# A change to a kernel

A Trainium2 kernel in Tile. Each change is traced through the code before it is run; then its result is given, and at the end why.

## The inputs

From the reference program:

~~~python
D_MODEL = 1024
BATCH = 1
SEQ = 256
DEPTH = 2
PLE_DIM = 256
N_HEADS = 16
HEAD_DIM = 64
ATT_DIM = N_HEADS * HEAD_DIM
NSA_KV_HEADS = 4
NSA_KV_DIM = NSA_KV_HEADS * HEAD_DIM
CMP_BLOCK = 32
CMP_STRIDE = 16
CMP_HIDDEN = 256
SEL_BLOCK = 64
SEL_TOPN = 16
WINDOW = 512
NSA_Q_BLOCK = 64
NSA_PROJ = ATT_DIM + 6 * NSA_KV_DIM + 3 * N_HEADS
MOBA_KV_HEADS = 4
MOBA_KV_DIM = MOBA_KV_HEADS * HEAD_DIM
MOBA_BLOCK = 256
MOBA_TOPK = 3
MOBA_Q_BLOCK = 16
N_GROUPS = 4
EXPERTS_PER_GROUP = 8
N_EXPERTS = N_GROUPS * EXPERTS_PER_GROUP
TOPK_IN_GROUP = 2
D_EXPERT = 128
NORM_EPS = 1e-6
FORCED_SCORE = 1e9
DEPTH_2 = 1
D_MIX = D_MODEL
D_POOL = D_MIX // 2
D_ATTN = D_MIX - D_POOL
POOL_WINDOWS = (2, 4, 8, 16)
N_POOL_GROUPS = len(POOL_WINDOWS)
POOL_GROUP_DIM = D_POOL // N_POOL_GROUPS
N_HEADS_2 = D_ATTN // HEAD_DIM
DILATION_PAIRS = ((128, 1), (512, 4), (2048, 16))
Q_BLOCK = 128
D_PROJ_IN = D_POOL + 3 * D_ATTN
D_FF = 2816
N_MOD = 9
EPS = 1e-6
_drawn_inputs = setup_inputs
def setup_inputs(seed=0):
    out = dict(first_inputs(seed))
    for name, value in second_inputs(seed + 1).items():
        if name != "x":
            out[name + "_2"] = value
    return out
def setup_inputs(seed=0):
    import zlib
    import numpy as np
    out = dict(_drawn_inputs(seed))
    spreads = {}
    factors = {'ln_ple': 2.721,
     'a_ck_pos': 4.009,
     'k_norm_shared': 3.111,
     'b_q_norm': 2.934,
     'moe_b_expert': 3.181,
     'b_ada_2': 4.014,
     'g_ffn1_2': 8.0,
     'g_mix_2': 6.733,
     'pool_scale_2': 8.0,
     'g_ffn2_2': 8.0}
    for name, (base, spread) in spreads.items():
        noise = np.random.default_rng([zlib.crc32(name.encode()), seed]).standard_normal(out[name].shape)
        drawn = base * np.exp(spread * noise) if base else spread * noise
        out[name] = jnp.asarray(drawn.astype(out[name].dtype))
    for name, factor in factors.items():
        out[name] = (out[name] * factor).astype(out[name].dtype)
    return out
~~~

## The kernel

This version passes the check below. Parts that the changes do not touch are left out, as marked.

~~~python
from contextlib import ExitStack
import numpy as np
import concourse.bass as bass
import concourse.tile as tile
from concourse import mybir
F32 = mybir.dt.float32
F32R = mybir.dt.float32r
BF16 = mybir.dt.bfloat16
I32 = mybir.dt.int32
AF = mybir.ActivationFunctionType
OP = mybir.AluOpType
AX = mybir.AxisListType
P = 128
T = 256
D = 1024
KT = 8
EPS = 1e-6
BIG = 1e30
CAP = 32
FF_GROUPS = [4, 4, 4, 4, 4, 2]
Z_WIDTHS = [512, 512, 304, 256, 512, 512]
class Packed:
    def __init__(self):
        self.at, self.n, self.parts = {}, 0, []
    def add(self, name, a):
        a = np.ascontiguousarray(a, dtype=np.float32).reshape(P, -1)
        self.at[name] = (self.n, a.shape[1])
        self.n += a.shape[1]
        self.parts.append(a)
    def array(self):
        return np.ascontiguousarray(np.concatenate(self.parts, axis=1))
def shape_constants():
    c, m = Packed(), Packed()
    q = np.arange(P)[:, None]
    dist = P + q - np.arange(T)[None]
    c.add("ident", np.eye(P))
    c.add("ones", np.ones((P, 1)))
    c.add("dist", np.where(dist >= 0, -dist, -BIG))
    n = np.arange(32)[None]
    t = np.arange(T).reshape(2, P)
    d_c = t[:, :, None] - (16 * n[None] + 31)
    d_c = np.where((d_c >= 0) & (n[None] < 15), -d_c, -BIG)
    c.add("dist_c", d_c.transpose(1, 0, 2))
    c.add("valid", (t >= 31).astype(np.float32).T)
    c.add("iota", np.tile(np.arange(256)[None], (P, 1)))
    slopes = (2.0 ** (-8.0 * np.arange(1, 17) / 16)).astype(np.float32)
    c.add("slope", np.tile(slopes[None], (P, 1)))
    half = (np.arange(P) // 64)[:, None]
    inv = (np.float64(0.125) / slopes).astype(np.float32)
    c.add("qsc", inv[2 * np.arange(8)[None] + half])
    slopes2 = (2.0 ** (-np.arange(1.0, 9.0))).astype(np.float32)
    inv2 = (0.125 / slopes2).astype(np.float32)
    c.add("qsc2", inv2[2 * np.arange(4)[None] + half])
    mult = ((dist <= 128).astype(np.float32) + (dist % 4 == 0) + (dist % 16 == 0)) * (dist >= 0)
    m.add("dist2", np.where(mult > 0, -dist, -BIG))
    m.add("mult", mult)
    t0 = np.arange(T)
    band = np.zeros((T, 4, T), np.float32)
    for g, w in enumerate((2, 4, 8, 16)):
        gap = t0[None] - t0[:, None]
        b = ((gap >= 0) & (gap < w)) / np.minimum(t0[None] + 1, w)
        band[:, g] = b - np.eye(T)
    m.add("tri", (q < np.arange(P)[None]).astype(np.float32))
    m.add("band", np.concatenate([band[:P].reshape(P, -1), band[P:, :, P:].reshape(P, -1)], axis=1))
    return c, m, slopes, slopes2
def columns(v):
    return np.asarray(v, np.float32).reshape(KT, P).T
def moving_units(w, widths, step=4):
    out, n0 = [], 0
    for width in widths:
        for k0 in range(0, w.shape[0] // P, step):
            b = w[k0 * P:(k0 + step) * P, n0:n0 + width].reshape(-1, P, width)
            out.append(np.ascontiguousarray(b.transpose(1, 0, 2)).ravel())
        n0 += width
    return np.concatenate(out)
def ffn_units(wg, wu, wd):
    out, f = [], 0
    for n in FF_GROUPS:
        for w in (wg, wu):
            out.append(moving_units(w[:, f * P:(f + n) * P], [n * P]))
        out.append(moving_units(wd[f * P:(f + n) * P], [D], 2))
        f += n
    return np.concatenate(out)
def lay_out(inp):
    a = {k: np.asarray(v) for k, v in inp.items()}
    c, m, _, _ = shape_constants()
    s = Packed()
    for name, v in (("ln_mix0", a["ln_mix"][0]), ("ln_mix1", a["ln_mix"][1]), ("kv_norm", a["kv_norm"]),
                    ("ln_ple0", a["ln_ple"][0]), ("ln_ple1", a["ln_ple"][1]), ("g_ffn1", a["g_ffn1_2"][0]),
                    ("g_mix", a["g_mix_2"][0]), ("ln_ffn0", a["ln_ffn"][0]),
                    ("ln_ffn1", a["ln_ffn"][1]), ("g_ffn2", a["g_ffn2_2"][0]), ("c", a["c_2"][0])):
        s.add(name, columns(v))
    s.add("b_ada", np.concatenate([columns(v) for v in a["b_ada_2"][0].reshape(9, D)], axis=1))
    def twice(v):
        return np.concatenate([v, v])[:, None]
    s.add("a_q_norm", twice(a["a_q_norm"][0]))
    for i in range(3):
        s.add(f"a_k_norm{i}", twice(a["a_k_norm"][0, i]))
    s.add("k_norm_shared", twice(a["k_norm_shared"]))
    s.add("b_q_norm", twice(a["b_q_norm"][0]))
    s.add("pool_scale", a["pool_scale_2"][0].reshape(4, P).T)
    s.add("pos", np.concatenate([a[n][0].reshape(16, P).T for n in ("a_ck_pos", "a_cv_pos")], axis=1))
    s.add("w2", np.concatenate([a[n][0].reshape(2, P, 64).transpose(1, 0, 2).reshape(P, 128)
                                for n in ("a_ck_w2", "a_cv_w2")], axis=1))
    for i in range(2):
        r = np.concatenate([a["moe_w_group"][i], np.zeros((D, 4), np.float32), a["moe_w_expert"][i]], axis=1)
        s.add(f"router{i}", r.reshape(KT, P, 40).transpose(1, 0, 2))
    rows = a["g_final_2"][None]
    bias = np.concatenate([a["moe_b_group"], np.full((2, 4), -BIG, np.float32), a["moe_b_expert"]], axis=1)
    w_in = a["a_w_in"][0]
    cols = np.r_[1024:2304, 2560:2608, 2304:2560, 0:1024]
    gu = np.stack([a["moe_w_gate"], a["moe_w_up"]], axis=2).reshape(16, 4, 2, 4, 2, P, P)
    gu = gu.transpose(0, 3, 5, 4, 1, 2, 6).reshape(16, 4, P, 2, 4, 256)
    dn = a["moe_w_down"].reshape(32, 2, P, 2, 512).transpose(0, 3, 2, 1, 4)
    w_in2 = a["w_in_2"][0]
    arrays = {
        "x": a["x"][0], "consts": c.array(), "mixc": m.array(), "small": s.array(), "rows": rows, "bias": bias,
        "w_a_in": moving_units(np.ascontiguousarray(w_in[:, cols]), Z_WIDTHS),
        "w_cmp": np.concatenate([moving_units(a[n][0], [256], 8) for n in ("a_ck_w1", "a_cv_w1")]),
        "w_a_out": moving_units(a["a_w_out"][0], [512, 512]),
        "w_kv": moving_units(a["w_kv_shared"], [512]),
        "w_b_q": moving_units(a["b_w_q"][0], [512, 512]),
        "w_b_out": moving_units(a["b_w_out"][0], [512, 512]),
        "moe_gu": np.ascontiguousarray(gu), "moe_dn": np.ascontiguousarray(dn),
        "w_gate": np.concatenate([moving_units(a["ple_w_gate"][i], [512, 512]) for i in range(2)]),
        "w_proj": np.concatenate([moving_units(a["ple_w_proj"][i], [D], 2) for i in range(2)]),
        "w_ada": moving_units(a["w_ada_2"][0], [512] * 18),
        "ffn1": ffn_units(a["w1_gate_2"][0], a["w1_up_2"][0], a["w1_down_2"][0]),
        "ffn2": ffn_units(a["w2_gate_2"][0], a["w2_up_2"][0], a["w2_down_2"][0]),
        "w_m_in": moving_units(w_in2, [512] * 4),
        "w_pool": np.ascontiguousarray(a["w_pool_2"][0].transpose(1, 0, 2)).reshape(P, 512),
        "w_m_out": moving_units(a["w_out_2"][0], [512, 512]),
        "pT": np.ascontiguousarray(a["p"][:, 0].transpose(0, 2, 1)).reshape(2, 2, P, T),
        "b_ada": np.ascontiguousarray(a["b_ada_2"][0]),
    }
    return arrays, c.at, m.at, s.at
class Block:
    def __init__(self, ctx, tc, A, out, c_at, m_at, s_at, dbg=None):
        self.tc, self.nc, self.A, self.out = tc, tc.nc, A, out
        self.c_at, self.m_at, self.s_at, self.dbg = c_at, m_at, s_at, dbg or {}
        pool = lambda name, bufs, **kw: ctx.enter_context(tc.tile_pool(name=name, bufs=bufs, **kw))
        self.cp = pool("const", 1)
        self.ep = pool("e", 6)
        self.raw = pool("raw", 8)
        self.split_p = pool("split", 4)
        self.w4p = pool("w4", 5)
        self.pp_p = pool("p", 2)
        self.wk = pool("work", 2)
        self.st = pool("stat", 2)
        self.pa = pool("pa", 4, space=bass.MemoryType.PSUM)
        self.pb = pool("pb", 4, space=bass.MemoryType.PSUM)
        self.dram = pool("dram", 2, space=bass.MemoryType.DRAM)
        self.flip = 0
    def dump(self, name, ap):
        if name in self.dbg:
            self.nc.gpsimd.dma_start(self.dbg[name], ap)
    def e(self, shape, dtype=F32):
        t = self.ep.tile(shape, dtype, tag="e", name="e")
        return t
    def w4(self, shape, dtype=F32):
        t = self.w4p.tile(shape, dtype, tag="w4", name="w4")
        return t
    def stat(self, shape, tag, dtype=F32, bufs=None):
        t = self.st.tile(shape, dtype, tag=tag, name=tag, bufs=bufs)
        return t
    def psa(self, shape):
        t = self.pa.tile(shape, F32, tag="a", name="a")
        return t
    def psb(self, shape):
        t = self.pb.tile(shape, F32, tag="b", name="b")
        return t
    def c(self, name, lo=0, hi=None):
        o, n = self.c_at[name]
        return self.consts[:, o + lo:o + (n if hi is None else hi)]
    def s(self, name, lo=0, hi=None):
        o, n = self.s_at[name]
        return self.small[:, o + lo:o + (n if hi is None else hi)]
    def copy(self, out, in_, scale=None):
        self.flip ^= 1
        if scale is not None and self.flip:
            self.nc.scalar.activation(out, in_, AF.Identity, scale=scale)
        elif scale is not None:
            self.nc.vector.tensor_scalar(out, in_, scale, None, op0=OP.mult)
        elif self.flip:
            self.nc.scalar.activation(out, in_, AF.Copy)
        else:
            self.nc.vector.tensor_copy(out, in_)
    def unit(self, name, off, n):
        src = self.A[name]
        r = self.raw.tile([P, 2048], F32, tag="raw", name="raw")
        self.nc.sync.dma_start(r[:, :n], bass.AP(tensor=src.tensor, offset=src.offset + off, ap=[[n, P], [1, n]]))
        return r
    def halves(self, raw, n, k):
        nc = self.nc
        m = n // 2
        for i in range(2):
            hi = self.split_p.tile([P, 1024], F32R, tag="hi", name="hi")
            lo = self.split_p.tile([P, 1024], F32R, tag="lo", name="lo")
            nc.scalar.activation(hi[:, :m], raw[:, i * m:(i + 1) * m], AF.Copy)
            nc.vector.tensor_tensor(lo[:, :m], raw[:, i * m:(i + 1) * m], hi[:, :m], op=OP.subtract)
            yield (i * (k // 2), hi[:, :m].rearrange("p (k n) -> p k n", k=k // 2),
                   lo[:, :m].rearrange("p (k n) -> p k n", k=k // 2))
    def parts(self, hi, lo, src, engine=None):
        self.nc.scalar.activation(hi, src, AF.Copy)
        (engine or self.nc.vector).tensor_tensor(lo, src, hi, op=OP.subtract)
    def mm3(self, out, l, r, start, stop, **kw):
        mm = self.nc.tensor.matmul
        mm(out, l[0], r[0], start=start, stop=False, **kw)
        mm(out, l[0], r[1], start=False, stop=False, **kw)
        mm(out, l[1], r[0], start=False, stop=stop, **kw)
    def rsqrt(self, y, v, n):
        nc = self.nc
        cols = v.shape[-1]
        h = self.stat([P, cols], "nh", bufs=1)
        q = self.stat([P, cols], "nq", bufs=1)
        guess = 0x5F3759DF + ((n.bit_length() // 2) << 23)
        nc.vector.tensor_scalar(y.bitcast(I32), v.bitcast(I32), -0.5, float(guess), op0=OP.mult, op1=OP.add)
        nc.vector.tensor_scalar(h, v, -0.5 / n, None, op0=OP.mult)
        for _ in range(3):
            nc.vector.tensor_tensor(q, y, y, op=OP.mult)
            nc.vector.tensor_tensor(q, q, h, op=OP.mult)
            nc.vector.scalar_tensor_tensor(y, q, 1.5, y, op0=OP.add, op1=OP.mult)
    def rstd(self):
        nc = self.nc
        ss = self.stat([P, 2, 2], "ss")
        for half in range(2):
            for t in range(2):
                junk = self.w4([P, 512])
                nc.scalar.activation(junk, self.h[:, t, half * 512:(half + 1) * 512], AF.Square,
                                     accum_out=ss[:, t, half:half + 1])
        v = self.stat([P, 2], "ssv")
        nc.vector.scalar_tensor_tensor(v, ss[:, :, 0], D * EPS, ss[:, :, 1], op0=OP.add, op1=OP.add)
        r = self.stat([P, 2], "rstd")
        self.rsqrt(r, v, D)
        return r
    def transposed(self, src, k):
        ps = self.psb([P, 2, T])
        for j in range(2):
            for t in range(2):
                self.nc.tensor.transpose(ps[:, j, t * P:(t + 1) * P], src[:, t, (2 * k + j) * P:(2 * k + j + 1) * P],
                                         self.ident)
        return ps
    def gained_T(self, gains):
        nc = self.nc
        outs = [(self.e([P, KT, T], F32R), self.e([P, KT, T], F32R)) for _ in gains]
        for k in range(KT // 2):
            ps = self.transposed(self.h, k)
            for g, (hi, lo) in zip(gains, outs):
                for j in range(2):
                    kk = 2 * k + j
                    nc.scalar.activation(hi[:, kk], ps[:, j], AF.Identity, scale=g[:, kk:kk + 1])
                    nc.vector.scalar_tensor_tensor(lo[:, kk], ps[:, j], g[:, kk:kk + 1], hi[:, kk],
                                                   op0=OP.mult, op1=OP.subtract)
        return outs
    def modulated_T(self, gain, shift, fill):
# ... lines 256 to 258 left out
        hi, lo = self.e([P, KT, T], F32R), self.e([P, KT, T], F32R)
        ps = [self.transposed(self.h, k) for k in range(2)]
# ... lines 261 to 263 left out
        rb = self.wk.tile([P, T], F32, tag="xn", name="rbc", bufs=4)
        nc.vector.tensor_copy(rb, pr)
        for k in range(KT // 2):
            if k >= 2:
                ps.append(self.transposed(self.h, k))
            for j in range(2):
                kk = 2 * k + j
                f = self.wk.tile([P, T], F32, tag="xn", name="xn", bufs=4)
# ... lines 272 to 274 left out
        return hi, lo
    def dense(self, x, name, widths, put, off=0, K=KT):
        for ci, w in enumerate(widths):
            ps = [self.psa([P, 512]) for _ in range(2)]
            for u in range(K // 4):
                raw = self.unit(name, off, 4 * w)
                off += 4 * P * w
                for k0, hi, lo in self.halves(raw, 4 * w, 4):
                    for kk in range(2):
                        k = 4 * u + k0 + kk
                        for t in range(2):
                            sl = slice(t * P, (t + 1) * P)
                            self.mm3(ps[t][:, :w], (x[0][:, k, sl], x[1][:, k, sl]), (hi[:, kk], lo[:, kk]),
                                     k == 0, k == K - 1)
            for t in range(2):
                put(ci, t, ps[t][:, :w])
        return off
    def dense_T(self, x, name, n, put, off):
        ps = [self.psb([P, 2, T]) for _ in range(2)]
        for u in range(2):
            raw = self.unit(name, off, 4 * n * P)
            off += 4 * P * n * P
            for k0, hi, lo in self.halves(raw, 4 * n * P, 4):
                for f in range(n):
                    for kk in range(2):
# ... lines 300 to 303 left out
        for i in range((n + 1) // 2):
            put(i, ps[i])
        return off
    def add_h(self, ci, t, ps):
        sl = slice(ci * 512, ci * 512 + 512)
        self.nc.vector.tensor_tensor(self.h[:, t, sl], self.h[:, t, sl], ps, op=OP.add)
    def head_rstd(self, src, n, tag):
        nc = self.nc
        v = self.stat([P, 2 * n], tag + "v", bufs=1)
        for t in range(2):
            sq = self.w4([P, n, 64])
            nc.scalar.activation(sq, src[t], AF.Square)
            nc.vector.tensor_reduce(v[:, t * n:(t + 1) * n], sq, axis=AX.X, op=OP.add)
        nc.vector.tensor_scalar(v, v, 64 * EPS, None, op0=OP.add)
        r = self.stat([P, 2 * n], tag + "r", bufs=1)
        self.rsqrt(r, v, 64)
        return r
    def q_gain(self, gain, sc):
        qg = self.stat([P, 8], "qg")
        self.nc.vector.tensor_scalar(qg, sc, gain, None, op0=OP.mult)
        return qg
    def q_T(self, QT, c, q, qg):
        nc = self.nc
        heads = [q[:, t].rearrange("p (h d) -> p h d", d=64) for t in range(2)]
        r = self.head_rstd(heads, 8, "qn")
        for t in range(2):
            nc.vector.tensor_tensor(heads[t], heads[t], r[:, t * 8:(t + 1) * 8, None].to_broadcast([P, 8, 64]),
                                    op=OP.mult)
        for k in range(2):
            ps = self.transposed(q, k)
            for j in range(2):
                i = 4 * c + 2 * k + j
                if j:
                    nc.scalar.activation(QT[:, i], ps[:, j], AF.Identity, scale=qg[:, i:i + 1])
                else:
                    nc.vector.tensor_scalar(QT[:, i], ps[:, j], qg[:, i:i + 1], None, op0=OP.mult)
    def k_T(self, br, k, gain):
        nc = self.nc
        heads = [k[:, t].rearrange("p (g d) -> p g d", d=64) for t in range(2)]
        r = self.head_rstd(heads, 4, "kn")
        kd = self.w4([P, 2, 4, 2, 64])
        for t in range(2):
            for hf in range(2):
                nc.vector.tensor_tensor(kd[:, t, :, hf], heads[t], r[:, 4 * t:4 * t + 4, None].to_broadcast([P, 4, 64]),
                                        op=OP.mult)
        kdf = kd.rearrange("p t g h d -> p t (g h d)")
        for i in range(2):
            self.put_k(4 * br + 2 * i, self.transposed(kdf, i), gain)
    def keys(self):
        kb = self.raw.tile([P, 4, 2, T], F32, tag="raw", name="kb")
        for hf in range(2):
            self.nc.gpsimd.memset(kb[64 * hf:64 * hf + 64, :, 1 - hf], 0.0)
        return kb
    def put_k(self, idx, ps, gain):
        nc = self.nc
        for hf, eng in ((0, "s"), (1, "v")):
            sl = slice(64 * hf, 64 * hf + 64)
            dst = self.KB[idx // 4][sl, idx % 4:idx % 4 + 2, hf, :]
            if gain is None:
                self.copy(dst, ps[sl])
            elif eng == "s":
                nc.scalar.activation(dst, ps[sl], AF.Identity, scale=gain[sl])
            else:
                nc.vector.tensor_scalar(dst, ps[sl], gain[sl], None, op0=OP.mult)
    def softmax_T(self, j, kb, QT, slopes, dist, mult, gate):
        nc = self.nc
        s0 = self.psa([P, 2, P])
        nc.tensor.matmul(s0, QT[:, j, 0:P], kb[:, :, 0:P], start=True, stop=True)
        s1 = self.psa([P, 2, T])
        nc.tensor.matmul(s1, QT[:, j, P:T], kb, start=True, stop=True)
        m = self.stat([P, 4], "m")
        p = self.pp_p.tile([P, 6 * P], F32, tag="p", name="p")
        p0, p1 = p[:, 0:2 * P].rearrange("p (h k) -> p h k", h=2), p[:, 2 * P:].rearrange("p (h k) -> p h k", h=2)
        blocks = [(p0[:, 0], s0[:, 0], P, 2 * P), (p0[:, 1], s0[:, 1], P, 2 * P),
                  (p1[:, 0], s1[:, 0], 0, 2 * P), (p1[:, 1], s1[:, 1], 0, 2 * P)]
        for i, (p, s, a, b) in enumerate(blocks):
            nc.vector.tensor_tensor_reduce(out=p, in0=s, in1=dist[:, a:b], scale=-float(slopes[2 * j + i % 2]),
                                           scalar=3e38, op0=OP.add, op1=OP.min, accum_out=m[:, i:i + 1])
        den = self.stat([P, 4], "den")
        for i, (p, s, a, b) in enumerate(blocks):
            if mult is None:
                nc.scalar.activation(p, p, AF.Exp, bias=m[:, i:i + 1], scale=-1.0, accum_out=den[:, i:i + 1])
            else:
                nc.scalar.activation(p, p, AF.Exp, bias=m[:, i:i + 1], scale=-1.0)
                nc.vector.tensor_tensor_reduce(out=p, in0=p, in1=mult[:, a:b], scale=1.0, scalar=0.0,
                                               op0=OP.mult, op1=OP.add, accum_out=den[:, i:i + 1])
        w = self.stat([P, 4], "w")
        nc.vector.tensor_scalar(den, den, 1e-30, None, op0=OP.max)
        nc.vector.reciprocal(w, den)
        if gate is not None:
            nc.vector.tensor_tensor(w.rearrange("p (t h) -> p t h", t=2), w.rearrange("p (t h) -> p t h", t=2),
                                    gate, op=OP.mult)
        for i, (p, s, a, b) in enumerate(blocks):
            nc.vector.tensor_scalar(p, p, w[:, i:i + 1], None, op0=OP.mult)
        pT = self.pp_p.tile([P, 2, 3 * P], F32, tag="pT", name="pT")
        for hh in range(2):
            ps = self.psb([P, 3 * P])
            nc.tensor.transpose(ps[:, 0:P], p0[:, hh], self.ident)
            nc.tensor.transpose(ps[:, P:2 * P], p1[:, hh, 0:P], self.ident)
            nc.tensor.transpose(ps[:, 2 * P:], p1[:, hh, P:T], self.ident)
            nc.scalar.activation(pT[:, hh], ps, AF.Copy)
        return pT
    def attend(self, oT, pT, v, start, stop):
        mm = self.nc.tensor.matmul
        for hh in range(2):
            mm(oT[64 * hh:64 * hh + 64, :], v(0, hh), pT[:, hh, 0:T], start=start, stop=False)
        for hh in range(2):
            mm(oT[64 * hh:64 * hh + 64, P:T], v(1, hh), pT[:, hh, T:], start=False, stop=stop)
    def compress(self, two):
# ... lines 413 to 416 left out
        for i in range(2):
            kv = self.w4([P, 4, T])
            for gg in range(2):
                ps = self.psb([P, 2, T])
# ... lines 421 to 433 left out
            for u in range(2):
                raw = self.unit("w_cmp", (2 * i + u) * P * 2048, 2048)
                for cc in range(8):
                    cp = 8 * u + cc
                    nc.tensor.matmul(hid[64 * i:64 * i + 64], blk[:, i, cp], raw[:, cc * 256:(cc + 1) * 256],
                                     start=(cp == 0), stop=(cp == 15))
        x2 = self.wk.tile([P, T], F32, tag="xn", name="x2", bufs=4)
# ... lines 441 to 445 left out
        ps = self.psb([P, 2, P])
        for f in range(2):
            nc.tensor.transpose(ps[:, f], x2[:, f * P:(f + 1) * P], self.ident)
        hk = self.w4([P, 2, 4, 32])
        hv = self.w4([P, 2, 4, 4, 32])
        nc.gpsimd.memset(hk, 0.0)
        nc.gpsimd.memset(hv, 0.0)
# ... lines 453 to 467 left out
        nc.scalar.activation(self.VC, pv, AF.Copy)
        junk = self.w4([P, 64])
        ss = self.stat([P, 1], "kcs")
        nc.scalar.activation(junk, pk, AF.Square, accum_out=ss)
        nc.vector.tensor_scalar(ss, ss, 64 * EPS, None, op0=OP.add)
        r = self.stat([P, 1], "kcr")
        self.rsqrt(r, ss, 64)
        kd = self.wk.tile([P, 2, 64], F32, tag="xn", name="kd", bufs=4)
        for hf in range(2):
            nc.vector.tensor_scalar(kd[:, hf], pk, r, None, op0=OP.mult)
        ps = self.psb([P, 4, 32])
        nc.tensor.transpose(ps.rearrange("p g n -> p (g n)"), kd.rearrange("p h d -> p (h d)"), self.ident)
        for hf in range(2):
            sl = slice(64 * hf, 64 * hf + 64)
            nc.vector.tensor_scalar(self.KC[sl, :, hf], ps[sl], self.s("a_k_norm0")[sl], None, op0=OP.mult)
    def compressed_softmax(self, c, QT, gates, PC):
        nc = self.nc
        pT = self.psb([P, 2, T])
        full = [P, 8, 32]
        for t in range(2):
            s = self.psa(full)
            for j in range(4):
                nc.tensor.matmul(s[:, 2 * j:2 * j + 2], QT[:, 4 * c + j, t * P:(t + 1) * P], self.KC[:, (4 * c + j) // 2],
                                 start=True, stop=True)
            p = self.wk.tile(full, F32, tag="xn", name="pc", bufs=4)
            nc.vector.tensor_tensor(p, s, self.c("dist_c", 32 * t, 32 * t + 32)[:, None, :].to_broadcast(full), op=OP.add)
            m = self.stat([P, 8], "mc")
            nc.vector.tensor_reduce(m, p, axis=AX.X, op=OP.max)
            nc.vector.tensor_tensor(p, p, m[:, :, None].to_broadcast(full), op=OP.subtract)
            nc.vector.tensor_tensor(p, p, self.c("slope", 8 * c, 8 * c + 8)[:, :, None].to_broadcast(full), op=OP.mult)
            nc.scalar.activation(p, p, AF.Exp)
            den = self.stat([P, 8], "denc")
            nc.vector.tensor_reduce(den, p, axis=AX.X, op=OP.add)
            nc.vector.tensor_scalar(den, den, 1e-30, None, op0=OP.max)
            w = self.stat([P, 8], "wc")
            nc.vector.reciprocal(w, den)
            nc.vector.scalar_tensor_tensor(w, w, self.c("valid", t, t + 1), gates[:, t, 8 * c:8 * c + 8, 0],
                                           op0=OP.mult, op1=OP.mult)
            nc.vector.tensor_tensor(p, p, w[:, :, None].to_broadcast(full), op=OP.mult)
            for g in range(2):
                nc.tensor.transpose(pT[:, g, t * P:(t + 1) * P], p[:, 4 * g:4 * g + 4].rearrange("p r n -> p (r n)"),
                                    self.ident)
        self.copy(PC[:, 2 * c:2 * c + 2], pT)
    def nsa(self):
        nc = self.nc
        x, = self.gained_T([self.s("ln_mix0")])
        r = self.rstd()
        off = 0
        two = [self.w4([P, 2, 4, 2, 64]) for _ in range(2)]
        def put_cmp(ci, t, ps):
            for i in range(2):
                a = ps[:, 256 * i:256 * i + 256].rearrange("p (g d) -> p g d", g=4)
                self.copy(two[i][:, t], a[:, :, None, :].to_broadcast([P, 4, 2, 64]), r[:, t:t + 1])
        off = self.dense(x, "w_a_in", [512], put_cmp, off)
        self.compress(two)
        V = self.e([P, 2, 2, 256])
        ks, kw = self.w4([P, 2, 256]), self.w4([P, 2, 256])
        gates = self.cp.tile([P, 2, 16, 3], F32, name="gates")
        def put_sel(ci, t, ps):
            self.copy(ks[:, t], ps[:, 0:256], r[:, t:t + 1])
            self.copy(V[:, 0, t], ps[:, 256:512], r[:, t:t + 1])
        def put_win(ci, t, ps):
            if ci:
                self.copy(V[:, 1, t], ps, r[:, t:t + 1])
                return
            self.copy(kw[:, t], ps[:, 0:256], r[:, t:t + 1])
            g = gates[:, t].rearrange("p h c -> p (h c)")
            nc.vector.tensor_scalar(g, ps[:, 256:304], r[:, t:t + 1], None, op0=OP.mult)
            nc.scalar.activation(g, g, AF.Tanh, scale=0.5)
            nc.vector.tensor_scalar(g, g, 0.5, 0.5, op0=OP.mult, op1=OP.add)
        off = self.dense(x, "w_a_in", [512], put_sel, off)
        self.KB = [self.keys() for _ in range(2)]
        self.k_T(0, ks, self.s("a_k_norm1"))
        off = self.dense(x, "w_a_in", [304, 256], put_win, off)
        self.k_T(1, kw, self.s("a_k_norm2"))
        qg = self.q_gain(self.s("a_q_norm"), self.c("qsc"))
        QT = self.e([P, 8, T])
        PC = self.e([P, 4, T])
        aT = None
        def pair(j):
            g = j // 2
            oT = self.psb([P, T])
            for br in range(2):
                pT = self.softmax_T(j, self.KB[br][:, g], QT, self.slopes, self.c("dist"), None,
                                    gates[:, :, 2 * j:2 * j + 2, 1 + br])
                self.attend(oT, pT, lambda t, hh: V[:, br, t, 64 * g:64 * g + 64], br == 0, False)
            for hh in range(2):
                o = 32 * ((2 * j + hh) % 4)
                nc.tensor.matmul(oT[64 * hh:64 * hh + 64], self.VC[o:o + 32, g], PC[o:o + 32, g],
                                 start=False, stop=True)
            self.parts(aT[0][:, j], aT[1][:, j], oT)
        self.ada_start()
        for c in range(2):
            q = self.w4([P, 2, 512])
            off = self.dense(x, "w_a_in", [512], lambda ci, t, ps: self.copy(q[:, t], ps, r[:, t:t + 1]), off)
            self.q_T(QT, c, q, qg)
            self.compressed_softmax(c, QT, gates, PC)
        aT = (self.e([P, KT, T], F32R), self.e([P, KT, T], F32R))
        for j in range(8):
            pair(j)
            self.fill("nsa", j)
            if j == 6:
                self.pp = self.project(0)
        self.dense(aT, "w_a_out", [512, 512], self.add_h)
    def moba(self):
        nc = self.nc
        xq, xk = self.gained_T([self.s("ln_mix1"), self.s("kv_norm")])
        r = self.rstd()
        k = self.w4([P, 2, 256])
        V = self.e([P, 2, 256])
        def put_kv(ci, t, ps):
            self.copy(k[:, t], ps[:, 0:256], r[:, t:t + 1])
            self.copy(V[:, t], ps[:, 256:512], r[:, t:t + 1])
        self.dense(xk, "w_kv", [512], put_kv)
        self.KB = [self.keys()]
        self.k_T(0, k, self.s("k_norm_shared"))
        qg = self.q_gain(self.s("b_q_norm"), self.c("qsc"))
        QT = self.e([P, 8, T])
        off = 0
        for c in range(2):
            q = self.w4([P, 2, 512])
            off = self.dense(xq, "w_b_q", [512], lambda ci, t, ps: self.copy(q[:, t], ps, r[:, t:t + 1]), off)
            self.q_T(QT, c, q, qg)
        aT = (self.e([P, KT, T], F32R), self.e([P, KT, T], F32R))
        for j in range(8):
            g = j // 2
            oT = self.psb([P, T])
            pT = self.softmax_T(j, self.KB[0][:, g], QT, self.slopes, self.c("dist"), None, None)
            self.attend(oT, pT, lambda t, hh: V[:, t, 64 * g:64 * g + 64], True, True)
            self.parts(aT[0][:, j], aT[1][:, j], oT)
            self.fill("moba", j)
            if j == 6:
                self.pp = self.project(1)
        self.dense(aT, "w_b_out", [512, 512], self.add_h)
    def route(self, i, xT):
        nc = self.nc
        if i == 0:
            self.tri = self.cp.tile([P, P], BF16, name="tri")
            tri = self.wk.tile([P, P], F32, tag="xn", name="tri_f", bufs=4)
            o, n = self.m_at["tri"]
            nc.gpsimd.dma_start(tri, self.A["mixc"][:, o:o + n])
            nc.vector.tensor_copy(self.tri, tri)
            self.eoff = self.cp.tile([P, 32], BF16, name="eoff")
            nc.vector.tensor_scalar(self.eoff, self.c("iota", 0, 32), CAP / P, None, op0=OP.mult)
        bias = self.stat([P, 40], "rb", bufs=1)
        b = self.A["bias"]
        nc.gpsimd.dma_start(bias, bass.AP(tensor=b.tensor, offset=b.offset + 40 * i, ap=[[0, P], [1, 40]]))
        wr = self.s(f"router{i}").rearrange("p (k n) -> p k n", n=40)
        pt = self.psb([P, 2, 40])
        L = self.stat([P, 2, 40], "L", bufs=1)
        for k in range(KT):
            for t in range(2):
                nc.tensor.matmul(pt[:, t], xT[:, k, t * P:(t + 1) * P], wr[:, k], start=(k == 0 and t == 0),
                                 stop=(k == KT - 1), skip_group_check=True)
        r = self.rstd()
        for t in range(2):
            nc.vector.scalar_tensor_tensor(L[:, t], pt[:, t], r[:, t:t + 1], bias, op0=OP.mult, op1=OP.add)
        gm = self.stat([P, 2, 8], "gm", bufs=1)
        gi = self.stat([P, 2, 8], "gi", mybir.dt.uint32, bufs=1)
        for t in range(2):
            nc.vector.max(gm[:, t], L[:, t, 0:8])
            nc.vector.max_index(gi[:, t], gm[:, t], L[:, t, 0:8])
        eq = self.stat([P, 2, 4], "geq", bufs=1)
        nc.vector.tensor_tensor(eq, self.c("iota", 0, 4)[:, None, :].to_broadcast([P, 2, 4]),
                                gi[:, :, 0:1].to_broadcast([P, 2, 4]), op=OP.not_equal)
        le = self.stat([P, 2, 4, 8], "le", bufs=1)
        nc.vector.scalar_tensor_tensor(le, eq[:, :, :, None].to_broadcast([P, 2, 4, 8]), -3e38,
                                       L[:, :, 8:40].rearrange("p t (g e) -> p t g e", g=4), op0=OP.mult, op1=OP.add)
        top = self.stat([P, 2, 8], "top", bufs=1)
        ix = self.stat([P, 2, 8], "ix", mybir.dt.uint32, bufs=1)
        for t in range(2):
            lt = le[:, t].rearrange("p g e -> p (g e)")
            nc.vector.max(top[:, t], lt)
            nc.vector.max_index(ix[:, t], top[:, t], lt)
        fx = self.stat([P, 2, 2], "fx", bufs=1)
        nc.vector.tensor_copy(fx, ix[:, :, 0:2])
        OH = self.stat([P, 2, 2, 32], "OH", bufs=1)
        nc.vector.tensor_tensor(OH, self.c("iota", 0, 32)[:, None, None, :].to_broadcast([P, 2, 2, 32]),
                                ix[:, :, 0:2, None].to_broadcast([P, 2, 2, 32]), op=OP.is_equal)
        Mb = self.stat([P, 2, 32], "Mb", BF16, bufs=1)
        nc.vector.tensor_tensor(Mb, OH[:, :, 0], OH[:, :, 1], op=OP.add)
        pr = self.psb([P, 2, 32])
        for t in range(2):
            nc.tensor.matmul(pr[:, t], self.ones_b, self.eoff, start=True, stop=False)
            if t:
                nc.tensor.matmul(pr[:, 1], self.ones_b, Mb[:, 0], start=False, stop=False)
            nc.tensor.matmul(pr[:, t], self.tri, Mb[:, t], start=False, stop=True)
        tmp = self.stat([P, 2, 2, 32], "sl", bufs=1)
        nc.vector.tensor_tensor(tmp, OH, pr[:, :, None, :].to_broadcast([P, 2, 2, 32]), op=OP.mult)
        slot = self.stat([P, 2, 2], "slot", bufs=1)
        nc.vector.tensor_reduce(slot, tmp, axis=AX.X, op=OP.add)
        over = self.stat([P, 2, 2], "over", bufs=1)
        nc.vector.scalar_tensor_tensor(over, fx, -float(CAP), slot, op0=OP.mult, op1=OP.add)
        nc.vector.tensor_scalar(over, over, CAP - 0.5, None, op0=OP.is_ge)
        nc.vector.scalar_tensor_tensor(slot, over, 1e6, slot, op0=OP.mult, op1=OP.add)
        return OH, Mb, slot, over, L, gm, top, r
    def route_rest(self, i, Mb, L, gm, top):
        nc = self.nc
        eg = self.stat([P, 2, 4], "eg", bufs=1)
        nc.vector.tensor_tensor(eg, L[:, :, 0:4], gm[:, :, 0:1].to_broadcast([P, 2, 4]), op=OP.subtract)
        nc.scalar.activation(eg, eg, AF.Exp)
        gw = self.stat([P, 2], "gw", bufs=1)
        nc.vector.tensor_reduce(gw, eg, axis=AX.X, op=OP.add)
        w = self.cp.tile([P, 2, 2], F32, name=f"moe_w{i}")
        ex = self.stat([P, 2], "ex", bufs=1)
        nc.vector.tensor_tensor(ex, top[:, :, 1], top[:, :, 0], op=OP.subtract)
        nc.scalar.activation(ex, ex, AF.Exp)
        den = self.stat([P, 2], "dn", bufs=1)
        nc.vector.scalar_tensor_tensor(den, ex, 1.0, gw, op0=OP.add, op1=OP.mult)
        nc.vector.reciprocal(w[:, :, 0], den)
        nc.vector.tensor_tensor(w[:, :, 1], w[:, :, 0], ex, op=OP.mult)
        pc = self.psb([P, 32])
        for t in range(2):
            nc.tensor.matmul(pc, self.ones_b, Mb[:, t], start=(t == 0), stop=(t == 1))
        full = self.stat([P, 32], "full", bufs=1)
        nc.vector.tensor_scalar(full, pc, CAP + 0.5, None, op0=OP.is_ge)
        n_full = self.stat([P, 1], "nfull", bufs=1)
        nc.vector.tensor_reduce(n_full, full, axis=AX.X, op=OP.add)
        n_full_i = self.stat([P, 1], "nfulli", I32, bufs=1)
        nc.vector.tensor_copy(n_full_i, n_full)
        first = self.next_full(full)
        return w, full, n_full_i, first
    def moe(self, i):
# ... lines 691 to 702 left out
        OH, Mb, slot, over, L, gm, top, r = self.route(i, xT)
# ... lines 704 to 709 left out
        def slots(gq):
            G = self.pp_p.tile([P, 2, 256], F32R, tag="pT", name="G")
            G1 = [self.pp_p.tile([P, 2, 256], F32, tag="p", name="G1") for _ in range(2)]
            for t in range(2):
                at = slg[:, gq, t] if gq else slot[:, t]
                nc.vector.tensor_scalar(G1[t][:, 0], self.c("iota"), at[:, 0:1], None, op0=OP.is_equal)
                nc.vector.scalar_tensor_tensor(G[:, t], self.c("iota"), at[:, 1:2], G1[t][:, 0],
                                               op0=OP.is_equal, op1=OP.add)
                nc.gpsimd.tensor_tensor(G1[t][:, 1], G[:, t], G1[t][:, 0], op=OP.subtract)
            st[gq] = [G, G1, self.e([P, KT, 256]), [], None]
# ... lines 720 to 733 left out
        def gather(gq, k):
            G, _, xg, _, _ = st[gq]
            ps = self.psb([P, 2, 256])
            for j in range(2):
                sl = slice((2 * k + j) * P, (2 * k + j + 1) * P)
                for n, (t, part) in enumerate(((0, 0), (0, 1), (1, 0), (1, 1))):
                    nc.tensor.matmul(ps[:, j], xh[part][:, t, sl], G[:, t], start=(n == 0), stop=(n == 3))
                self.copy(xg[:, 2 * k + j], ps[:, j], gain[:, 2 * k + j:2 * k + j + 1])
        def gate_up(gq, pp, u):
            _, _, xg, pgs, _ = st[gq]
            if u == 0:
                pgs.append(self.psa([P, 2, P]))
            q8 = 8 * i + 2 * gq + pp
            wg = self.unit("moe_gu", (4 * q8 + u) * P * 2048, 2048).rearrange("p (k x n) -> p k x n", k=2, x=4)
            for kk in range(2):
                k = 2 * u + kk
                for x in range(4):
                    o = pp * P + 32 * x
                    nc.tensor.matmul(pgs[pp][32 * x:32 * x + 32], xg[:, k, o:o + 32], wg[:, kk, x],
                                     start=(k == 0), stop=(k == KT - 1))
        def weights_down(q8):
            wd = []
            for n in range(2):
                for y in range(2):
                    d = self.split_p.tile([P, 2, 512], F32, tag=("hi", "lo")[y], name="wd")
                    nc.sync.dma_start(d, self.A["moe_dn"][2 * q8 + y, n])
                    wd.append(d)
            return wd
        def finish(gq, pp, wd):
# ... lines 763 to 766 left out
            GT = self.wk.tile([P, T], F32R, tag="GT", name="GT")
# ... lines 768 to 770 left out
            hb = self.wk.tile([P, P], F32, tag="hb", name="hb")
# ... lines 772 to 776 left out
            hT = self.wk.tile([P, P], F32, tag="hT", name="hT")
            nc.scalar.activation(hT, pt, AF.Copy)
            yh, yl = self.w4([P, D], F32R), self.w4([P, D], F32R)
            for n in range(2):
                py = self.psa([P, 512])
# ... lines 782 to 788 left out
        def combine(back):
            for n in range(2):
                for t in range(2):
                    ps = self.psa([P, 512])
                    for b, (GT, y) in enumerate(back):
                        nc.tensor.matmul(ps, GT[:, t * P:(t + 1) * P], y[:, n * 512:(n + 1) * 512],
                                         start=(b == 0), stop=(b == len(back) - 1))
                    self.add_h(n, t, ps)
# ... lines 797 to 843 left out
    def overflow(self, i, xT, r, w, OH, over, full, n_full, first):
        nc = self.nc
        n = nc.values_load(n_full[0:1, 0:1], min_val=0, max_val=32)
        with self.tc.If(n > 0):
            self.whole_expert(i, xT, r, w, OH, over, *first)
        with self.tc.If(n > 1):
            with self.tc.For_i(1, n, 1) as _:
                self.whole_expert(i, xT, r, w, OH, over, *self.next_full(full))
    def whole_expert(self, i, xT, r, w, OH, over, one, ei):
# ... lines 853 to 857 left out
        wg = self.raw.tile([P, KT, 256], F32, tag="raw", name="raw")
# ... lines 859 to 861 left out
        wd = self.raw.tile([P, 2, 512], F32, tag="raw", name="raw")
# ... lines 863 to 880 left out
        rb = self.wk.tile([P, T], F32, tag="xn", name="rbo", bufs=4)
        nc.vector.tensor_copy(rb, pr)
        gu = self.w4([P, 2, T])
        nc.vector.tensor_tensor(gu, pg, rb[:, None, :].to_broadcast([P, 2, T]), op=OP.mult)
        hT = self.wk.tile([P, T], F32, tag="xn", name="hTo", bufs=4)
# ... lines 886 to 895 left out
    def project(self, i):
        nc = self.nc
        ph = self.w4([P, 2, T], F32R)
        pl = self.w4([P, 2, T], F32R)
        f = self.w4([P, 2, T])
        nc.gpsimd.dma_start(f, self.A["pT"][i].rearrange("k p t -> p k t"))
        self.parts(ph, pl, f)
        pp = self.e([P, 2, D])
        raw = self.unit("w_proj", i * P * 2048, 2048)
        ws = list(self.halves(raw, 2048, 2))
        for t in range(2):
            sl = slice(t * P, (t + 1) * P)
            for n in range(2):
                ps = self.psa([P, 512])
                for k, hi, lo in ws:
                    self.mm3(ps, (ph[:, k, sl], pl[:, k, sl]),
                             (hi[:, 0, n * 512:(n + 1) * 512], lo[:, 0, n * 512:(n + 1) * 512]), k == 0, k == 1)
                nc.scalar.activation(pp[:, t, n * 512:(n + 1) * 512], ps, AF.Copy, scale=0.5)
        return pp
    def ple(self, i):
# ... lines 916 to 920 left out
        pp = self.pp
        def put(ci, t, ps):
            sl = slice(ci * 512, (ci + 1) * 512)
            g = self.w4([P, 512])
            nc.scalar.activation(g, ps, AF.Tanh, scale=rh[:, t:t + 1])
            nc.vector.scalar_tensor_tensor(g, g, 1.0, pp[:, t, sl], op0=OP.add, op1=OP.mult)
            nc.vector.tensor_tensor(self.h[:, t, sl], self.h[:, t, sl], g, op=OP.add)
        self.dense(x, "w_gate", [512, 512], put, off=i * D * D)
    def ada_start(self):
        nc = self.nc
        sc = self.stat([P, KT], "sc", bufs=1)
        nc.scalar.activation(sc, self.s("c"), AF.Tanh, scale=0.5)
        nc.vector.scalar_tensor_tensor(sc, sc, 1.0, self.s("c"), op0=OP.add, op1=OP.mult)
        self.c32 = self.cp.tile([P, KT, 32], F32, name="c32")
        nc.gpsimd.memset(self.c32, 0.0)
        nc.vector.tensor_scalar(self.c32[:, :, 0], sc, 0.5, None, op0=OP.mult)
        self.mods = self.cp.tile([P, 9, KT], F32, name="mods")
    def ada(self, n):
        nc = self.nc
        v, hf = divmod(n, 2)
        ps = self.psa([P, 512])
        for u in range(2):
            raw = self.unit("w_ada", (2 * n + u) * P * 2048, 2048)
            for c in range(4):
                nc.tensor.matmul(ps[32 * c:32 * c + 32], self.c32[:, 4 * u + c], raw[:, c * 512:(c + 1) * 512],
                                 start=(u == 0), stop=(u == 1))
        rows = self.w4([P, 512])
        self.copy(rows, ps)
        pm = self.psb([P, 4])
        for k in range(4):
# ... lines 951 to 956 left out
    def add_gated(self, i):
        gt = self.w4([P, D])
        for n in range(2):
            ps = self.psb([P, 4, P])
# ... lines 961 to 963 left out
            self.nc.scalar.activation(gt[:, n * 512:(n + 1) * 512], ps.rearrange("p k n -> p (k n)"), AF.Copy,
                                      scale=1.0 if i == 1 else 0.5)
        def put(ci, t, ps):
            sl = slice(ci * 512, ci * 512 + 512)
            y = self.w4([P, 512])
            self.nc.vector.tensor_tensor(y, ps, gt[:, sl], op=OP.mult)
            self.nc.vector.tensor_tensor(self.h[:, t, sl], self.h[:, t, sl], y, op=OP.add)
        return put
    def ffn(self, i, name):
        nc = self.nc
        x = self.modulated_T(self.mods[:, 3 * i + 1], self.mods[:, 3 * i], ("ffn", i))
        acc = [[self.psa([P, 512]) for _ in range(2)] for _ in range(2)]
        off, pending, done = 0, None, 0
        n_tiles = sum(FF_GROUPS)
        def down(n, hT, off, done):
            for u in range(n // 2):
                raw = self.unit(name, off, 2048)
                off += P * 2048
                for k0, hi, lo in self.halves(raw, 2048, 2):
                    f = 2 * u + k0
                    for t in range(2):
                        sl = slice(t * P, (t + 1) * P)
                        for h in range(2):
                            hs = slice(h * 512, (h + 1) * 512)
                            self.mm3(acc[t][h], (hT[0][:, f, sl], hT[1][:, f, sl]), (hi[:, 0, hs], lo[:, 0, hs]),
                                     done + f == 0, done + f == n_tiles - 1)
        for n in FF_GROUPS:
# ... lines 991 to 993 left out
            for _ in range(2):
                off = self.dense_T(x, name, n, lambda b, ps: banks.append(ps), off)
            nb = n // 2
            for b in range(nb):
                pg, pu = banks[b], banks[nb + b]
                f = self.w4([P, 2, T])
                nc.scalar.activation(f, pg, AF.Tanh, scale=0.5)
                nc.vector.scalar_tensor_tensor(f, f, 1.0, pg, op0=OP.add, op1=OP.mult)
                nc.vector.scalar_tensor_tensor(f, f, 0.5, pu, op0=OP.mult, op1=OP.mult)
                self.parts(hT[0][:, 2 * b:2 * b + 2], hT[1][:, 2 * b:2 * b + 2], f)
            if pending:
                down(*pending)
            pending = (n, hT, off, done)
            done += n
            off += n * P * D
        down(*pending)
        put = self.add_gated(i)
# ... lines 1011 to 1013 left out
    def mixer(self):
        nc = self.nc
        x = self.modulated_T(self.mods[:, 4], self.mods[:, 3], ("mixer", 0))
        A = self.A["mixc"]
# ... lines 1018 to 1021 left out
        b1 = band[:, 1024:].rearrange("p (g t) -> p g t", g=4)
        dm = self.w4([P, 2 * T])
        nc.gpsimd.dma_start(dm, A[:, 0:2 * T])
        wp = self.w4([P, 512])
        nc.gpsimd.dma_start(wp, self.A["w_pool"])
        both = self.e([P, 2, 2, 512])
        u, v = both[:, 0], both[:, 1]
        QT = self.e([P, 4, T])
        per = D * 512
        self.dense(x, "w_m_in", [512], lambda ci, t, ps: self.copy(u[:, t], ps), off=0)
        def put_q(b, ps):
            for j in range(2):
                nc.scalar.activation(QT[:, 2 * b + j], ps[:, j], AF.Identity, scale=self.c("qsc2", 2 * b + j, 2 * b + j + 1))
        self.dense_T(x, "w_m_in", 4, put_q, per)
        self.KB = [self.keys()]
        self.dense_T(x, "w_m_in", 4, lambda b, ps: self.put_k(2 * b, ps, None), 2 * per)
        self.dense(x, "w_m_in", [512], lambda ci, t, ps: self.copy(v[:, t], ps), off=3 * per)
        aT = (self.e([P, KT, T], F32R), self.e([P, KT, T], F32R))
        for g in range(4):
# ... lines 1041 to 1044 left out
            pl = self.wk.tile([P, T], F32, tag="xn", name="pool", bufs=4)
            self.copy(pl, ps)
            ps = self.psb([P, T])
            nc.tensor.matmul(ps, wp[:, sl], pl, start=True, stop=True)
# ... lines 1049 to 1051 left out
        for j in range(4):
            oT = self.psb([P, T])
            pT = self.softmax_T(j, self.KB[0][:, j], QT, self.slopes2, dm[:, 0:T], dm[:, T:], None)
            self.attend(oT, pT, lambda t, hh: v[:, t, j * P + 64 * hh:j * P + 64 * hh + 64], True, True)
            self.parts(aT[0][:, 4 + j], aT[1][:, 4 + j], oT)
        self.dense(aT, "w_m_out", [512, 512], self.add_gated(1))
    def finish(self):
        nc = self.nc
        r = self.rstd()
        g = self.w4([P, D])
        rows = self.A["rows"]
        nc.gpsimd.dma_start(g, bass.AP(tensor=rows.tensor, offset=rows.offset, ap=[[0, P], [1, D]]))
        o = self.e([P, 2, D])
        for t in range(2):
            nc.vector.scalar_tensor_tensor(o[:, t], self.h[:, t], r[:, t:t + 1], g, op0=OP.mult, op1=OP.mult)
            nc.sync.dma_start(self.out[t * P:(t + 1) * P], o[:, t])
    FILL = {("nsa", j): n for j, n in enumerate(([0], [1], [2], [3], [4], [5], [], []))}
    FILL.update({("moba", j): n for j, n in enumerate(([8], [9], [10], [11], [14], [15], [], []))})
    FILL.update({("ffn", 0): [6, 7], ("mixer", 0): [12, 13], ("ffn", 2): [16, 17]})
    def fill(self, where, j):
        for n in self.FILL[where, j]:
            self.ada(n)
    def run(self):
        nc = self.nc
        n_c, n_s = self.A["consts"].shape[1], self.A["small"].shape[1]
        self.h = self.cp.tile([P, 2, D], F32, name="h")
        self.consts = self.cp.tile([P, n_c], F32, name="consts")
        self.small = self.cp.tile([P, n_s], F32, name="small")
# ... lines 1080 to 1085 left out
        self.ones_b = self.cp.tile([P, P], BF16, name="ones_b")
        nc.vector.memset(self.ones_b, 1.0)
        _, _, self.slopes, self.slopes2 = shape_constants()
        self.KC = self.cp.tile([P, 4, 2, 32], F32, name="kc")
        nc.gpsimd.memset(self.KC, 0.0)
        self.VC = self.cp.tile([P, 4, 64], F32, name="vc")
# ... lines 1092 to 1110 left out
def build(tc, A, out, c_at, m_at, s_at, dbg=None):
    with ExitStack() as ctx:
        Block(ctx, tc, A, out, c_at, m_at, s_at, dbg).run()
def kernel(**inputs):
    import concourse.bacc as bacc
    from concourse.bass_utils import run_bass_kernel_spmd
    arrays, c_at, m_at, s_at = lay_out(inputs)
    nc = bacc.Bacc("TRN2", target_bir_lowering=False, num_devices=1)
    A = {k: nc.dram_tensor("in_" + k, v.shape, mybir.dt.from_np(v.dtype), kind="ExternalInput").ap()
         for k, v in arrays.items()}
    out = nc.dram_tensor("out_0", (T, D), F32, kind="ExternalOutput").ap()
    with tile.TileContext(nc) as tc:
        build(tc, A, out, c_at, m_at, s_at)
    r = run_bass_kernel_spmd(nc, [{"in_" + k: v for k, v in arrays.items()}], core_ids=[0])
    return r.results[0]["out_0"].reshape(1, T, D)
~~~

## The check

Each version is built for the chip and then run in the instruction-level simulator with its race detector on. The run must end, and the outputs must be finite and agree with the reference within bounds. A version can fail by a data race, a semaphore race, a deadlock, NaN or inf, wrong values, a read of memory that it has not written, or a refusal by the build. The simulator fills memory that was never written with NaN and refuses most reads of bytes that still belong to an earlier tile. Tile gives a tile its slot at its first write; tiles of one tag take their slots in the order in which the code first writes them, while other ready work may be reordered; a deadlock over slots is found when the kernel is built. The race detector takes semaphore waits and drains, with what follows from them, as order. Queue order serves between TensorE's matmuls and transposes, except in the row-tile case below; on another engine it does not order a compute instruction's write after an earlier compute instruction's read, whatever the distance. It also counts as data races, when nothing orders them, two engines on one PSUM bank and 32-partition quadrant, reads included; two matmuls from different row tiles of one tiling mode into one bank and quadrant; and two Pool instructions in which different Q7 cores both read or both write the same 16 partitions, the cores being counted from each operand's start partition. A wait on an engine's compute instruction covers its earlier compute instructions. Most reads of SBUF or PSUM bytes last written under another tensor's name are refused, padding included.

## Change 1, to the kernel above

~~~diff
--- before.py
+++ after.py
@@ -140,8 +140,8 @@
         self.c_at, self.m_at, self.s_at, self.dbg = c_at, m_at, s_at, dbg or {}
         pool = lambda name, bufs, **kw: ctx.enter_context(tc.tile_pool(name=name, bufs=bufs, **kw))
         self.cp = pool("const", 1)
-        self.ep = pool("e", 6)
-        self.raw = pool("raw", 8)
+        self.ep = pool("e", 5)
+        self.raw = pool("raw", 9)
         self.split_p = pool("split", 4)
         self.w4p = pool("w4", 5)
         self.pp_p = pool("p", 2)
~~~

### Trace

1. The diff has one hunk in `Block.__init__`, with two edits.
   - `pool("e", 6)` becomes `pool("e", 5)`: tag "e" has one slot fewer.
   - `pool("raw", 8)` becomes `pool("raw", 9)`: tag "raw" has one slot more.
   - No shape, PSUM bank, index or instruction changes.

2. Space. The largest printed "e" tile is `[P, KT, T]` in 4-byte elements, 8 * 256 * 4 = 8192 bytes per partition; `both` `[P, 2, 2, 512]` and `pp` `[P, 2, D]` come to the same. A "raw" tile is 2048 * 4 = 8192 bytes; `keys()` with `[P, 4, 2, T]` is also 8192. The printed tiles therefore give a net change of zero.

3. Can the extra "raw" slot do harm? Units and `kb` rotate through nine slots instead of eight. A further slot only relaxes the wait of a later first write, and the releases still follow the last readers. Nothing in `unit` or `keys` depends on the count. This edit closes as harmless.

4. Does the "e" tag still fit in `nsa`, first part? In code order: `x, = self.gained_T(...)` takes two tiles (hi, lo). `V = self.e([P, 2, 2, 256])` is the third, first written in `put_sel`. `QT` is the fourth, written in `q_T`; `PC` is the fifth, written by `self.copy(PC[:, 2 * c:2 * c + 2], pT)`. While c = 1 still runs `self.dense(x, "w_a_in", ...)`, x hi, x lo, V, QT and PC are live: five of five. Part of `compress` is left out; it comes before V, and any "e" tile there could only add demand.

5. Next, `aT = (self.e(...), self.e(...))`. Its first writes are in `pair(0)` through `self.parts(aT[0][:, j], aT[1][:, j], oT)`. The last reader of x is the c = 1 dense, which does not depend on aT. So both x slots come free and aT takes them. Live now: V, QT, PC, aT hi, aT lo, again five of five. First trips j = 0 to 5 allocate no further "e" tile; `fill` calls `ada`, whose printed lines use psa, psb, raw and w4.

6. Trip j = 6: after `pair(6)`, `self.pp = self.project(0)` runs. Inside it `pp = self.e([P, 2, D])` is a sixth tile, first written by `nc.scalar.activation(pp[:, t, n * 512:(n + 1) * 512], ps, AF.Copy, scale=0.5)`. With six slots it had one free. With five, one of V, QT, PC, aT hi, aT lo has to be released first.

7. Who still uses those after `project(0)`? `pair(7)`, g = 3: `QT[:, j, 0:P]` in `softmax_T`, `V[:, br, t, 64 * g:64 * g + 64]` in `attend`, `PC[o:o + 32, g]` in the closing matmuls, and writes of both aT tiles at column 7. The aT tiles are then read by `self.dense(aT, "w_a_out", ...)`. So no slot is released before `pair(7)` is through with at least one of V, QT and PC.

8. Can `pair(7)` be pulled ahead of the stalled activation? Other ready work may be reordered, but first writes within one tag stay in code order. `project` takes `ps = self.psa([P, 512])` four times, for (t, n) = (0,0), (0,1), (1,0), (1,1). Pool "pa" has four slots. Each of these tiles is read only by the activation into `pp`, so each holds its slot until `pp` has one.

9. `pair(7)` begins with `s0 = self.psa([P, 2, P])` and then `s1`, which in tag "a" come after all four `ps` of `project`. `s0` therefore needs the release of one of the four `ps`.
   - That release needs the activation into `pp`.
   - The activation needs an "e" slot.
   - That slot needs the readers of V, QT or PC in `pair(7)`.
   - Even the last read of QT, in the scores of j = 7, writes `s0` and `s1`.

   The ring is closed, and no schedule that keeps order within a tag opens it.

10. Other places, briefly. `moba` holds xq (2), xk (2), V = 5; then xq, V, QT; then V, QT, aT (2), pp = 5, which fits. The printed "e" tiles of `mixer` peak at x (2), `both`, QT, and later `both`, QT, aT (2), within five. `moe` and `ffn` are partly left out and are not counted.

11. Weighing: the raw edit closes, space is balanced, and the certain fault is the slot cycle between "e" and "a" at j = 6 and 7 of `nsa`. A cycle over slots is found when the kernel is built, before any value is computed. The forecast is a deadlock.

Verdict before the run: it deadlocks (chance of passing: 3 in 100).

### Result

The version deadlocked.

~~~text
DeadlockException: Deadlock detected!
Tile rb_4641 (needed by I-4642, InstDMACopy from kernel.py::614) is waiting for a slot of tag 'rb' (without tag= or offset=, a tile's tag is its name) of pool 'stat' (bufs=1); all of that tag's slots are held by rb_2024.
Tile e_1721 (needed by I-1739, InstActivation from kernel.py::913) is waiting for a slot of tag 'e' (without tag= or offset=, a tile's tag is its name) of pool 'e' (bufs=5); all of that tag's slots are held by e_1018, e_1019, e_381, e_699, e_700.
Tile a_1765 (needed by I-1766, InstMatmult from kernel.py::371) is waiting for a slot of tag 'a' (without tag= or offset=, a tile's tag is its name) of pool 'pa' (bufs=4); all of that tag's slots are held by a_1732, a_1740, a_1748, a_1756.
Tile hi_1921 (needed by I-1923, InstActivation from kernel.py::199) is waiting for a slot of tag 'hi' (without tag= or offset=, a tile's tag is its name) of pool 'split' (bufs=4); all of that tag's slots are held by hi_1849, hi_1865, hi_1883, hi_1899.
Tile raw_2279 (needed by I-2280, InstDMACopy from kernel.py::191) is waiting for a slot of tag 'raw' (without tag= or offset=, a tile's tag is its name) of pool 'raw' (bufs=9); all of that tag's slots are held by kb_459, kb_462, raw_1919, raw_1953, raw_2151, raw_2172, raw_2193, raw_2203, raw_2269.
If the tiles on a line above must be live at the same time, raise bufs= for their tag or give some of them another tag.
  line 1122, in kernel: with tile.TileContext(nc) as tc:
~~~

## Why change 1 failed

Another version passed the same check. Against the failing version:

~~~diff
--- before.py
+++ after.py
@@ -17,6 +17,7 @@
 EPS = 1e-6
 BIG = 1e30
 CAP = 32
+EARLY = 0
 FF_GROUPS = [4, 4, 4, 4, 4, 2]
 Z_WIDTHS = [512, 512, 304, 256, 512, 512]
 class Packed:
@@ -140,8 +141,8 @@
         self.c_at, self.m_at, self.s_at, self.dbg = c_at, m_at, s_at, dbg or {}
         pool = lambda name, bufs, **kw: ctx.enter_context(tc.tile_pool(name=name, bufs=bufs, **kw))
         self.cp = pool("const", 1)
-        self.ep = pool("e", 5)
-        self.raw = pool("raw", 9)
+        self.ep = pool("e", 6)
+        self.raw = pool("raw", 8)
         self.split_p = pool("split", 4)
         self.w4p = pool("w4", 5)
         self.pp_p = pool("p", 2)
@@ -557,14 +558,17 @@
                                  start=False, stop=True)
             self.parts(aT[0][:, j], aT[1][:, j], oT)
         self.ada_start()
+        q = [self.w4([P, 2, 512]) for _ in range(2)]
         for c in range(2):
-            q = self.w4([P, 2, 512])
-            off = self.dense(x, "w_a_in", [512], lambda ci, t, ps: self.copy(q[:, t], ps, r[:, t:t + 1]), off)
-            self.q_T(QT, c, q, qg)
-            self.compressed_softmax(c, QT, gates, PC)
+            off = self.dense(x, "w_a_in", [512], lambda ci, t, ps: self.copy(q[c][:, t], ps, r[:, t:t + 1]), off)
+        self.q_T(QT, 0, q[0], qg)
+        self.compressed_softmax(0, QT, gates, PC)
         aT = (self.e([P, KT, T], F32R), self.e([P, KT, T], F32R))
         for j in range(8):
             pair(j)
+            if j == EARLY:
+                self.q_T(QT, 1, q[1], qg)
+                self.compressed_softmax(1, QT, gates, PC)
             self.fill("nsa", j)
             if j == 6:
                 self.pp = self.project(0)
@@ -584,10 +588,10 @@
         qg = self.q_gain(self.s("b_q_norm"), self.c("qsc"))
         QT = self.e([P, 8, T])
         off = 0
+        q = [self.w4([P, 2, 512]) for _ in range(2)]
         for c in range(2):
-            q = self.w4([P, 2, 512])
-            off = self.dense(xq, "w_b_q", [512], lambda ci, t, ps: self.copy(q[:, t], ps, r[:, t:t + 1]), off)
-            self.q_T(QT, c, q, qg)
+            off = self.dense(xq, "w_b_q", [512], lambda ci, t, ps: self.copy(q[c][:, t], ps, r[:, t:t + 1]), off)
+        self.q_T(QT, 0, q[0], qg)
         aT = (self.e([P, KT, T], F32R), self.e([P, KT, T], F32R))
         for j in range(8):
             g = j // 2
@@ -595,6 +599,8 @@
             pT = self.softmax_T(j, self.KB[0][:, g], QT, self.slopes, self.c("dist"), None, None)
             self.attend(oT, pT, lambda t, hh: V[:, t, 64 * g:64 * g + 64], True, True)
             self.parts(aT[0][:, j], aT[1][:, j], oT)
+            if j == EARLY:
+                self.q_T(QT, 1, q[1], qg)
             self.fill("moba", j)
             if j == 6:
                 self.pp = self.project(1)
~~~

The message's deciding links are its second and third, tags "e" and "a". In `nsa`, after `pair(6)`, five "e" tiles are live: `V`, `QT`, `PC` and the two `aT` tiles, which by the order of their `self.e` calls are most likely e_381, e_699, e_700, e_1018 and e_1019. `pp = self.e([P, 2, D])` in `project(0)` is a sixth, e_1721, first written by the activation `AF.Copy, scale=0.5` (I-1739).

`project` also takes four `ps = self.psa([P, 512])`: a_1732, a_1740, a_1748 and a_1756 fit these. Only that activation reads them, so all four slots of "pa" stay held. `pair(7)` then needs a_1765, which fits `s0` in `softmax_T`. Yet only `pair(7)`, and the `w_a_out` dense after it, make the last uses of the five "e" tiles. The cycle is closed. The waits on `hi`, `raw` and `rb` are likely consequences further down the code.

The deciding rule, that tiles of one tag are first written in code order, comes from the check's statement; the message supplies the holders. In the passing kernel `pool("e", 6)` left one slot for `pp`. The repair's return to `pool("e", 6)` cures the fault: 1 + 1 + 1 + 2 + 1 = 6. Its `pool("raw", 8)` gives back the space.

On a chip. The build stops while the instructions are being ordered, so no program exists and nothing reaches a chip.

The trace in hindsight. The forecast was right, by the real cause. Steps 6 to 9 decided it: `pp` as the sixth tile, four undrained `ps` against four "pa" slots, and `pair(7)` behind them. The message lists five holders of "e" and four of "a", matching those counts. Step 10's `mixer` count rested on partly left-out lines, since the tile behind `band` is not printed, and its `moba` count assumes the earlier `pp` is already free. No run shows either with five slots, as the build stops at the `nsa` cycle (not run). The result settles that no "e" tile beyond the five counted was holding a slot there, and that the `raw` edit did not open the cycle.

To carry over. When a pool loses a slot, count that tag's live tiles at every point where a helper such as `project` allocates in the middle of a loop, and check whether the helper also fills a second tag that the remaining trips need before they can release the first.
